# A change to a kernel

A Trainium2 kernel in Tile for eight cores. Each change is traced through the code before it is run; then its result is given, and at the end why.

## The inputs

From the reference program:

~~~python
D_MODEL = 1024
BATCH = 1
SEQ = 1024
DEPTH = 1
GRID_W = 64
CTX_LEN = 256
MIX_WIDTH = D_MODEL
FOURIER_HEAD_DIM = 64
FOURIER_WIDTH = MIX_WIDTH // 4
FOURIER_HEADS = FOURIER_WIDTH // FOURIER_HEAD_DIM
SSD_WIDTH = MIX_WIDTH - FOURIER_WIDTH
SSD_HEAD_DIM = 64
SSD_HEADS = SSD_WIDTH // SSD_HEAD_DIM
SSD_GROUPS = 4
SSD_STATE = 128
GROUP_STATE = SSD_GROUPS * SSD_STATE
CONV_WIDTH = 3
CHUNK = 128
D_FF = 2816
N_MOD = 9
MACARON_WEIGHT = 0.5
EPS = 1e-6
CONV_DIM = GROUP_STATE + SSD_WIDTH + GROUP_STATE
PROJ_WIDTH = FOURIER_WIDTH + SSD_WIDTH + CONV_DIM + 2 * SSD_HEADS
kernel_name = 'hybrid_fourier_ssd_dit_layer'
_drawn_inputs = setup_float32
def setup_float32(seed: int = 0) -> dict:
    key = jax.random.key(0)
    ks = iter(jax.random.split(key, 32))
    f32 = jnp.float32
    L = DEPTH
    def normal(shape, scale=1.0):
        return scale * jax.random.normal(next(ks), shape, f32)
    def gain(shape):
        return 1.0 + 0.1 * jax.random.normal(next(ks), shape, f32)
    d = {}
    d['x'] = normal((BATCH, SEQ, D_MODEL))
    d['c'] = normal((BATCH, D_MODEL))
    d['ctx'] = normal((BATCH, CTX_LEN, D_MODEL))
    d['c_ctx'] = normal((D_MODEL,))
    d['ada_w'] = normal((L, D_MODEL, N_MOD * D_MODEL), D_MODEL ** -0.5)
    d['ada_b'] = normal((L, N_MOD * D_MODEL), 0.02)
    d['ffn1_norm_pre'] = gain((L, D_MODEL))
    d['ffn1_norm_post'] = gain((L, D_MODEL))
    d['ffn1_w_gate'] = normal((L, D_MODEL, D_FF), D_MODEL ** -0.5)
    d['ffn1_w_up'] = normal((L, D_MODEL, D_FF), D_MODEL ** -0.5)
    d['ffn1_w_down'] = normal((L, D_FF, D_MODEL), D_FF ** -0.5)
    d['mix_norm_pre'] = gain((L, D_MODEL))
    d['mix_norm_post'] = gain((L, D_MODEL))
    d['w_in'] = normal((L, D_MODEL, PROJ_WIDTH), D_MODEL ** -0.5)
    d['fourier_w'] = normal((L, FOURIER_HEADS, FOURIER_HEAD_DIM, FOURIER_HEAD_DIM), FOURIER_HEAD_DIM ** -0.5)
    d['conv_w'] = normal((L, CONV_WIDTH, CONV_DIM), CONV_WIDTH ** -0.5)
    d['conv_b'] = normal((L, CONV_DIM), 0.02)
    dt_init = jnp.exp(jax.random.uniform(next(ks), (L, 2, SSD_HEADS), f32, math.log(1e-3), math.log(1e-1)))
    d['dt_bias'] = dt_init + jnp.log(-jnp.expm1(-dt_init))
    d['a_log'] = jnp.log(jax.random.uniform(next(ks), (L, 2, SSD_HEADS), f32, 1.0, 16.0))
    d['d_skip'] = gain((L, SSD_HEADS))
    d['ssd_norm'] = gain((L, SSD_WIDTH))
    d['w_out'] = normal((L, MIX_WIDTH, D_MODEL), MIX_WIDTH ** -0.5)
    d['ffn2_norm_pre'] = gain((L, D_MODEL))
    d['ffn2_norm_post'] = gain((L, D_MODEL))
    d['ffn2_w_gate'] = normal((L, D_MODEL, D_FF), D_MODEL ** -0.5)
    d['ffn2_w_up'] = normal((L, D_MODEL, D_FF), D_MODEL ** -0.5)
    d['ffn2_w_down'] = normal((L, D_FF, D_MODEL), D_FF ** -0.5)
    return d
def setup_float32(seed=0):
    import zlib
    import numpy as np
    out = dict(_drawn_inputs(seed))
    spreads = {}
    factors = {'ctx': 4.456, 'c_ctx': 2.676, 'conv_b': 5.161, 'd_skip': 4.935}
    for name, (base, spread) in spreads.items():
        noise = np.random.default_rng([zlib.crc32(name.encode()), seed]).standard_normal(out[name].shape)
        drawn = base * np.exp(spread * noise) if base else spread * noise
        out[name] = jnp.asarray(drawn.astype(out[name].dtype))
    for name, factor in factors.items():
        out[name] = (out[name] * factor).astype(out[name].dtype)
    return out
def setup_inputs():
    return {k: jnp.asarray(v).astype(jnp.bfloat16) for k, v in setup_float32(0).items()}
~~~

## The kernel

This version passes the check below. Parts that the changes do not touch are left out, as marked.

~~~python
import contextlib
import numpy as np
import ml_dtypes
import concourse.bass as bass
from concourse import mybir
from concourse.libnrt import PhysicalAddress, get_dma_mask_from_physical, logical_to_physical_core_id
BF = mybir.dt.bfloat16
F32 = mybir.dt.float32
ACT = mybir.ActivationFunctionType
ALU = mybir.AluOpType
G8 = [list(range(8))]
ORD = {mybir.EngineType.PE, mybir.EngineType.Activation, mybir.EngineType.DVE, mybir.EngineType.SP}
NX = 130
NCX = 34
NT = NX + NCX
EPS = 1e-6
RING = 20
NEG = -1.0e9
def input_shard_spec():
    r8 = ("core_a", "core_b", "hbm")
    return {"ada_w": (None, r8, None), "c": (None, r8), "c_ctx": (r8,)}
def _to_rank0(arm):
    node = arm.node_id_4 & 1
    base = arm.logical - arm.logical % 8
    ps = arm.pa.phys
    assert logical_to_physical_core_id(arm.logical, node, trn_type="TRN2") == ps
    pd = logical_to_physical_core_id(base, node, trn_type="TRN2")
    mask = get_dma_mask_from_physical(ps, pd)
    return arm.logical % 8, PhysicalAddress.from_phys(pd), mask, bin(mask).count("1")
def _consts():
# ... lines 31 to 46 left out
    for r in range(8):
# ... lines 48 to 67 left out
        after, before = (gt, lt) if fwd else (lt, gt)
# ... lines 69 to 74 left out
        for mm in range(8):
            m[1, :, mm, :, mm] = 0.0
            for jj in range(8):
                src = range(jj) if fwd else range(jj + 1, 8)
                for ii in src:
                    m[0, ii, mm, jj, mm] = 0.0
# ... lines 81 to 85 left out
def kernel(tc, ins, outs):
# ... lines 87 to 100 left out
    ):
        _ms = es.enter_context(tc.manual_schedule(engines=ORD))
        def sb(shape, dt, name, bufs=1, tag=None):
            return ap_.tile(shape, dt, name=name, tag=tag or name, bufs=bufs)
        def ps(shape, name, dt=F32, tag=None, bufs=2):
            return pp.tile(shape, dt, name=name, tag=tag or name, bufs=bufs)
        rows = lambda ap: ap.rearrange("(r p) -> r p", p=128)
        cvec = cp.tile([128, 2], BF, name="cvec")
# ... lines 109 to 113 left out
        wg0, wu0 = (wpool.tile([128, 8, 256], BF, name="wgt", tag="wg", bufs=RING) for _ in range(2))
# ... lines 115 to 117 left out
        pc = cp.tile([128, 2156], BF, name="pc")
        nc.sync.dma_start(out=pc[:, 2048:2156], in_=d_pc[bass.ds(pid, 1), :, 2048:2156].rearrange("o p f -> p (o f)"))
        sh = cp.tile([128, 11 * 128], BF, name="sh")
# ... lines 121 to 127 left out
        v1 = cp.tile([80, 128], BF, name="v1")
        nc.sync.dma_start(out=v1[0:72, :], in_=rows(ins["ada_b"][0]))
        nc.sync.dma_start(out=v1[72:80, :], in_=rows(ins["ffn1_norm_pre"][0]))
        CT = pc[:, 0:2048].rearrange("p (i s l) -> p i s l", i=8, s=2)
        HM = pc[:, 2048:2052]
        SEL = pc[0:64, 2052:2088]
        SMASK = pc[:, 2088:2152]
        CMASK, E0, E1 = pc[:, 2152:2153], pc[0:2, 2153:2154], pc[0:2, 2154:2155]
        v3 = cp.tile([40, 128], BF, name="v3")
        v2 = cp.tile([62, 128], BF, name="v2")
        rowv = cp.tile([128, 1852], BF, name="rowv")
        nc.gpsimd.memset(rowv[:], 0.0)
        scn = cp.tile([16, 192], F32, name="scn")
        fw = cp.tile([128, 2, 128], BF, name="fw")
        nc.gpsimd.memset(fw[:], 0.0)
        def ada_load(t0, nt):
            dst = awx[:, 2048:6144] if t0 == 40 else awb[:, (t0 - 16) * 128:(t0 - 16 + nt) * 128]
            nc.sync.dma_start(out=dst, in_=ins["ada_w"][0][:, t0 * 128:(t0 + nt) * 128])
        late = []
        def small(o, i):
            late.append(lambda: nc.sync.dma_start(out=o, in_=i))
# ... lines 149 to 162 left out
        DEP = mybir.DependencyInfo(mybir.DependencyClass.Sync, mybir.DependencyReason.DATA)
        gate = []
        def stream(out_, in_, depth):
            ins_ = nc.sync.dma_start(out=out_, in_=in_)
            ins_ = getattr(ins_, "ins", ins_)
            if gate:
                tc.add_manual_dep(ins_, gate.pop(), DEP)
            if depth and len(chain) >= depth:
                tc.add_manual_dep(ins_, chain[-depth].name, DEP)
            chain.append(ins_)
        def load_cols(w, c0, width, depth=0):
            t = wpool.tile([128, 8, 256], BF, name="wgt", tag="wg", bufs=RING)
            stream(t[:, :, 0:width], w[:, c0:c0 + width].rearrange("(k p) n -> p k n", p=128), depth)
            return t
        def load_down(w, q, depth=0, blocks=((0, 8), (8, 8), (16, 6))):
            ts = {}
            for f0, n in blocks:
                t = wpool.tile([128, 8, 256], BF, name="wdt", tag="wg", bufs=RING)
                stream(t[:, 0:n, :], w[f0 * 128:(f0 + n) * 128, q * 256:(q + 1) * 256].rearrange("(k p) n -> p k n", p=128), depth)
                ts.update({f0 + k: t[:, k, :] for k in range(n)})
            return ts
        def load_ffn(pre, depth=0, hook=None):
            g, u = [], []
            for i in range(11):
                g.append(load_cols(ins[pre + "_w_gate"][0], i * 256, 256, depth) if i else wg0)
                if hook:
                    hook(2 * i)
                u.append(load_cols(ins[pre + "_w_up"][0], i * 256, 256, depth) if i else wu0)
                if hook:
                    hook(2 * i + 1)
# ... lines 193 to 198 left out
        sc = cp.tile([128, 2], BF, name="sc")
        nc.scalar.activation(sc[:], cvec[:], ACT.Silu)
        mhalf = cp.tile([128, 1], F32, name="mhalf")
        nc.vector.memset(mhalf[:], -0.5)
        onesb = cp.tile([128, 512], BF, name="onesb")
        nc.vector.memset(onesb[:], 1.0)
        ones = onesb[:, 0:128]
        onesm = cp.tile([128, 1], BF, name="onesm")
        nc.vector.memset(onesm[:], 1.0 / 1024.0)
        onesm2 = cp.tile([128, 1], BF, name="onesm2")
        nc.vector.memset(onesm2[:], 2.0 / 1024.0)
        mods = cp.tile([128, 72, 2], F32, name="mods")
        v1t = cp.tile([128, 128], F32, name="v1t")
        v2t = cp.tile([128, 62], F32, name="v2t")
        def ada_part(t0, nt, name, tag, pt=("s", 1)):
            pa = ps([128, 32, 2], "pa", tag=pt[0], bufs=pt[1])
            src = awb if t0 else awx
            t0 = t0 - 16 if t0 else 0
            for t in range(nt):
                nc.tensor.matmul(pa[:, t, :], lhsT=src[:, (t0 + t) * 128:(t0 + t + 1) * 128], rhs=sc[:],
                                 start=True, stop=True, skip_group_check=True)
            mine = cp.tile([128, 2 * nt], F32, name="mine" + name)
            mc = nc.vector.tensor_copy(mine[:], pa[:, 0:nt, :].rearrange("p t v -> p (t v)"))
            allp = sb([128, 8, 2 * nt], F32, "allp" + name, tag=tag)
            with tc.collective(replica_groups=G8, shared_outs=[allp[:]], sems=1) as cc:
                inc = cc.remote_dma_broadcast_einops(allp[:], mine[:], remote_sem=cc.sems[0], repeat="R p f -> S p R f")
                trig = cc.last_trigger
                cc.wait_inc(cc.sems[0], inc, acquire=[allp[:]])
            t0 = t0 + 16 if src is awb else 0
            mv = mods[:, t0:t0 + nt, :]
            def finish(between=None):
                nc.vector.tensor_reduce(out=mv.rearrange("p t v -> p (t v)"), in_=allp[:].rearrange("p r f -> p f r"), axis=mybir.AxisListType.X, op=ALU.add)
                if between:
                    between()
                nc.vector.tensor_tensor(mv, mv, v1t[:, t0:t0 + nt].unsqueeze(2).to_broadcast([128, nt, 2]), op=ALU.add)
            return finish, getattr(mc, "ins", mc)
        def scale_vec(mi, gi, name):
            t = cp.tile([128, 8, 2], F32, name=name)
            nc.vector.scalar_tensor_tensor(t[:], mods[:, mi * 8:mi * 8 + 8, :], 1.0,
                                           v1t[:, gi:gi + 8].unsqueeze(2).to_broadcast([128, 8, 2]),
                                           op0=ALU.add, op1=ALU.mult)
            return t
        def gate_vec(mi, gi, w, name):
            t = cp.tile([128, 8, 2], F32, name=name)
            nc.vector.scalar_tensor_tensor(t[:], mods[:, mi * 8:mi * 8 + 8, :], w,
                                           v1t[:, gi:gi + 8].unsqueeze(2).to_broadcast([128, 8, 2]),
                                           op0=ALU.mult, op1=ALU.mult)
            return t
        fin_a, trig_a = ada_part(0, 16, "a", "gy")
        def hook(i):
            if i == 1:
                gate.append(trig_a.name)
            elif i == 5:
                ada_load(16, 8)
            if i >= 2 and late:
                late.pop(0)()
# ... lines 255 to 260 left out
        nc.vector.scalar_tensor_tensor(junk2[:], xc[:], 1.0, xc[:], op0=ALU.mult, op1=ALU.mult, accum_out=ms0[0:64, 1:2])
        nc.vector.tensor_scalar(ms0[:], ms0[:], 1.0 / 1024.0, EPS, op0=ALU.mult, op1=ALU.add)
        ms0b = sb([128, 2], BF, "ms0b")
        nc.gpsimd.tensor_tensor(ms0b[:], ms0[:], mhalf[:, 0:1].to_broadcast([128, 2]), op=ALU.pow)
        XT = sb([128, 8, NT], BF, "XT", bufs=2, tag="X2")
# ... lines 266 to 285 left out
        def xn_mul(q):
            nc.vector.tensor_tensor(xn0[:, 2 * q:2 * q + 2, :], XT[:, 2 * q:2 * q + 2, :], rb0[:].unsqueeze(1).to_broadcast([128, 2, NT]), op=ALU.mult)
# ... lines 288 to 292 left out
        def ssq_mm(p, sq, k, n):
            m = n // 2
            for b in range(2):
                nc.tensor.matmul(p[0:m, b:b + 1], lhsT=sq[:, k, b * m:b * m + m], rhs=onesm[:],
                                 start=(k == 0 and b == 0), stop=(k == 7), skip_group_check=True)
        def affine_k(h, xn, k, A, bi, groups):
            g = None
            for (c0, c1, v) in groups:
                a, s_ = A[:, k, v:v + 1], mods[:, bi * 8 + k, v:v + 1]
                if v == 1 and k not in (3, 7):
                    g = nc.gpsimd.tensor_scalar(h[:, k, c0:c1], xn[:, k, c0:c1], a, s_, op0=ALU.mult, op1=ALU.add)
                    g = getattr(g, "ins", g)
                elif v == 0 and k % 2 == 0:
                    nc.scalar.activation(h[:, k, c0:c1], xn[:, k, c0:c1], ACT.Identity, scale=a, bias=s_)
                else:
                    nc.vector.tensor_scalar(h[:, k, c0:c1], xn[:, k, c0:c1], a, s_, op0=ALU.mult, op1=ALU.add)
            return g
        def warm(n):
            p = ps([128, 512], "warm", tag="d", bufs=3)
            for _ in range(n):
                nc.tensor.matmul(p[:], lhsT=onesb[:, 0:128], rhs=onesb[:], start=True, stop=True, skip_group_check=True)
        def post_pre(ydts, X, sX, Gt, A, bi, groups, fill):
# ... lines 315 to 319 left out
            def sums(k):
                for j, src in enumerate((sq[:, k, :], prods[:, 0, k, :], prods[:, 1, k, :])):
                    for b in range(2):
                        nc.tensor.matmul(p[0:m, 2 * j + b:2 * j + b + 1], lhsT=src[:, b * m:b * m + m], rhs=(onesm, onesm, onesm2)[j][:],
                                         start=(k == 0 and j == 0 and b == 0), stop=(k == 7), skip_group_check=True)
# ... lines 325 to 334 left out
            sums(7)
            warm(6)
            st6 = sb([82, 6], F32, "st6")
            r12 = sb([82, 4], F32, "r12")
            rb12 = sb([82, 4], BF, "rb12")
            ms = sb([82, 2], F32, "ms", bufs=2)
            nc.vector.tensor_scalar(ms[:], p[0:m, 0:2], EPS, None, op0=ALU.add)
            nc.vector.tensor_copy(st6[:], p[0:m, 0:6])
            nc.gpsimd.tensor_tensor(r12[:, 0:2], ms[:], mhalf[0:m, 0:1].to_broadcast([m, 2]), op=ALU.pow)
            nc.scalar.activation(rb12[:, 0:2], r12[:, 0:2], ACT.Copy)
            t1 = sb([82, 2], F32, "t1")
            for src, dst in ((st6[:, 4:6], t1), (sX, t1)):
                for b in range(2):
                    a_ = st6[:, 2 + b:3 + b] if dst is t1 and src is not sX else t1[:, b:b + 1]
                    nc.vector.scalar_tensor_tensor(t1[:, b:b + 1], a_, r12[:, b:b + 1], src[:, b:b + 1], op0=ALU.mult, op1=ALU.add)
            nc.vector.tensor_scalar(t1[:], t1[:], 0.0, EPS, op0=ALU.max, op1=ALU.add)
            nc.gpsimd.tensor_tensor(rb12[:, 2:4], t1[:], mhalf[0:m, 0:1].to_broadcast([m, 2]), op=ALU.pow)
            rbs = []
# ... lines 353 to 364 left out
            steps = {
                "y": lambda q: nc.vector.tensor_tensor(yg[:, s2[q], :], yg[:, s2[q], :], rbs[0], op=ALU.mult),
                "x": lambda q: nc.vector.tensor_tensor(X2[:, s2[q], :], X[:, s2[q], :], yg[:, s2[q], :], op=ALU.add),
                "n": lambda q: nc.vector.tensor_tensor(xn[:, s2[q], :], X2[:, s2[q], :], rbs[1], op=ALU.mult),
                "h": lambda q: [affine_k(h, xn, k, A, bi, groups) for k in (2 * q, 2 * q + 1)],
# ... lines 370 to 379 left out
        def ffn_up(h, n, gw, uw, between=None, korder=range(8)):
            a = sb([128, 4096], BF, "ffa", tag="A")[:, 0:22 * NT].rearrange("p (f n) -> p f n", f=22)
            for i in range(11):
                pg = ps([128, 2, 256], "pg", tag="g")
                pu = ps([128, 2, 256], "pu", tag="u")
                if i == 0:
                    for j, k in enumerate(korder):
                        for w, p in ((gw[i], pg), (uw[i], pu)):
                            for f in range(2):
                                nc.tensor.matmul(p[:, f, 0:n], lhsT=w[:, k, f * 128:(f + 1) * 128], rhs=h[:, k, 0:n],
                                                 start=(j == 0 and f == 0), stop=(j == 7), skip_group_check=True)
                else:
                    for w, p in ((gw[i], pg), (uw[i], pu)):
                        for f in range(2):
# ... lines 394 to 398 left out
                sg = sb([128, 2, NT], BF, "sg", bufs=2)
                nc.scalar.activation(sg[:, :, 0:n], pg[:, :, 0:n], ACT.Silu)
                nc.vector.tensor_tensor(a[:, 2 * i:2 * i + 2, 0:n], pu[:, :, 0:n], sg[:, :, 0:n], op=ALU.mult)
            return a
        def ffn_down(a, n, dw):
            for q in range(4):
                pys = [ps([128, 512], "py", tag="d", bufs=3) for _ in range(2)]
                for e, f0, f1 in ((0, 0, 16), (1, 0, 16), (0, 16, 22), (1, 16, 22)):
                    for f in range(f0, f1):
                        nc.tensor.matmul(pys[e][:, 0:n], lhsT=dw[q][f][:, e * 128:e * 128 + 128], rhs=a[:, f, 0:n],
                                         start=(f == 0), stop=(f == 21))
                    if f1 == 22:
                        yield pys[e][:, 0:n]
        GR = [(0, NX, 0), (NX, NT, 1)]
        GX = [(0, 128, 0)]
# ... lines 414 to 417 left out
        diag = cp.tile([128, 42, 128], BF, name="diag")
        a24 = cp.tile([128, 48], F32, name="a24")
        dbig = cp.tile([128, 768], BF, name="dbig")
        fm = cp.tile([128, 2, 256], BF, name="fm")
        gb = cp.tile([128, 1024], BF, name="gb")
        sX = cp.tile([82, 2], F32, name="sX")
        E0f = cp.tile([2, 2], F32, name="E0f")
# ... lines 425 to 454 left out
        win = ins["w_in"][0]
        wcol = {}
        def load_win(cols, depth):
            for c0 in cols:
                wcol[c0] = load_cols(win, c0, 24 if c0 == 2816 else 256, depth)
        ada_load(24, 16)
        load_win((2816, 2304), 0)
        nc.sync.dma_start(out=sh[:, 128:1408], in_=d_sh[:, 128:1408])
        g2, u2 = [], []
        def load_gu(i, depth):
            g2.append(load_cols(ins["ffn2_w_gate"][0], i * 256, 256, depth))
            u2.append(load_cols(ins["ffn2_w_up"][0], i * 256, 256, depth))
# ... lines 467 to 471 left out
        minec = cp.tile([128, 64], F32, name="minec")
        def fill0():
            warm(8)
        def fill1():
            pf = ps([128, 2, 256], "pf", tag="d", bufs=3)
            fm_ps.append(pf)
            for pr in range(2):
                nc.tensor.matmul(pf[:, pr, 0:128], lhsT=C2, rhs=fw[:, pr, :], start=True, stop=True, skip_group_check=True)
                nc.tensor.matmul(pf[:, pr, 128:256], lhsT=S2, rhs=fw[:, pr, :], start=True, stop=True, skip_group_check=True)
            warm(3)
        def set_Am():
            nc.vector.scalar_tensor_tensor(Am[:], mods[:, 32:40, :], 1.0, v1t[:, 88:96].unsqueeze(2).to_broadcast([128, 8, 2]),
                                           op0=ALU.add, op1=ALU.mult)
        Am = cp.tile([128, 8, 2], F32, name="Am")
        def fill3():
            f, t = ada_part(24, 16, "d", "gy", ("u", 2))
            later["fin"] = f
            gate.append(t.name)
            load_win((2560,), 0)
            ada_load(40, 32)
            load_win((1536, 1792, 2048), 0)
            load_win((0, 1024, 1280), 2)
        def fill2(X2):
            warm(2)
        XA, h = post_pre(ffn_down(act1, NT, d1), XT, sX, Gt1, Am, 3, GR, (fill0, fill1, fill2, fill3))
        pdt = ps([128, 512], "pdt", tag="s", bufs=1)
# ... lines 498 to 500 left out
        for k in range(8):
            nc.tensor.matmul(pdt[:, 0:24], lhsT=h[:, k, 1:129], rhs=wcol[2816][:, k, 0:24], start=False, stop=(k == 7), skip_group_check=True)
            nc.tensor.matmul(pdt[:, 24:48], lhsT=h[:, k, 35:163], rhs=wcol[2816][:, k, 0:24], start=False, stop=(k == 7), skip_group_check=True)
            for i in range(2):
                for a in range(2):
                    nc.tensor.matmul(pj[i][:, a, 0:NT], lhsT=wcol[2304 + 256 * i][:, k, a * 128:(a + 1) * 128], rhs=h[:, k, 0:NT],
                                     start=(k == 0 and a == 0), stop=(k == 7), skip_group_check=True)
            nc.tensor.transpose(pxa[:, k, :], XA[:, k, 1:129], IDN)
        ut = sb([128, 14, NT], BF, "ut")
        open_pj = []
        def half(a0, a, n, tag="g"):
            if a == 0:
                open_pj.append(ps([128, 2, 256], "pj", tag=tag, bufs=3 if tag == "d" else 2))
            p = open_pj[-1]
            col = 1024 + (a0 + a) * 128
            for k in range(8):
                nc.tensor.matmul(p[:, a, 0:n], lhsT=wcol[col - col % 256][:, k, col % 256:col % 256 + 128], rhs=h[:, k, 0:n],
                                 start=(k == 0), stop=(k == 7), skip_group_check=True)
            if a == 1:
                nc.vector.tensor_copy(ut[:, a0:a0 + 2, 0:n], p[:, :, 0:n])
        def proj(a0, n):
            half(a0, 0, n)
            half(a0, 1, n)
        def mask(t0, t1, ctx):
            for c0, st, m0 in ((0, 129, 0), (130, 33, 2))[0:2 if ctx else 1]:
                nc.vector.tensor_tensor(ut[:, t0:t1, c0:c0 + st + 1:st], ut[:, t0:t1, c0:c0 + st + 1:st],
                                        HM[:, m0:m0 + 2].unsqueeze(1).to_broadcast([128, t1 - t0, 2]), op=ALU.mult)
        def conv_rows(t0, w, win0, m0, brow, dst, tag="u"):
            p = ps([128, 512], "pcv", tag=tag, bufs=3 if tag == "d" else 2)
            nc.tensor.matmul(p[:, 0:w * 128], lhsT=ones, rhs=rowv[:, brow:brow + w * 128],
                             start=True, stop=False, skip_group_check=True)
            for a in range(w):
                for k in range(3):
                    nc.tensor.matmul(p[:, a * 128:(a + 1) * 128], lhsT=ut[:, t0 + a, win0 + k:win0 + k + 128], rhs=diag[:, k * 14 + t0 + a, :],
                                     start=False, stop=(k == 2), skip_group_check=True)
            nc.scalar.activation(dst[m0:128, :], p[m0:128, 0:w * 128], ACT.Silu)
        def conv_cols(t0, brow, dst):
            p = ps([128, 4, 128], "pcv", tag="u")
            for a in range(4):
                nc.tensor.matmul(p[:, a, :], lhsT=rowv[:, brow + a * 128:brow + (a + 1) * 128], rhs=ones,
                                 start=(a == 0), stop=False, skip_group_check=True)
                for k in range(3):
                    nc.tensor.matmul(p[:, a, :], lhsT=diag[:, k * 14 + t0 + a, :], rhs=ut[:, t0 + a, k:k + 128],
                                     start=False, stop=(k == 2), skip_group_check=True)
            nc.scalar.activation(dst[:], p[:], ACT.Silu)
        dtv = sb([128, 48], F32, "dtv")
        tmp = sb([128, 48], F32, "dttmp")
# ... lines 548 to 552 left out
        nc.scalar.activation(tmp[:], tmp[:], ACT.Ln, bias=1.0)
        nc.vector.scalar_tensor_tensor(dtv[:], dtr_[:], 0.0, tmp[:], op0=ALU.max, op1=ALU.add)
        dta = sb([128, 48], BF, "dta")
        nc.vector.tensor_tensor(dta[:], dtv[:], a24[:], op=ALU.mult)
# ... lines 557 to 561 left out
        def decays():
            d3 = dta[:].rearrange("p (b c) -> p b c", b=2)
            o3 = pdc[:, 0:48].rearrange("p (b c) -> p b c", b=2)
            nc.tensor.matmul(pdc[:, 48:96], lhsT=ones, rhs=dta[:], start=True, stop=True, skip_group_check=True)
            nc.tensor.matmul(o3[:, :, 0:12], lhsT=LS, rhs=d3[:, :, 0:12], start=True, stop=True, skip_group_check=True)
            nc.tensor.matmul(o3[:, :, 12:24], lhsT=US, rhs=d3[:, :, 12:24], start=True, stop=True, skip_group_check=True)
            nc.vector.tensor_scalar(lam2[:], pdc[0:2, 48:72], E0f[:, 0:1], None, op0=ALU.mult)
            i = nc.vector.scalar_tensor_tensor(lam2[:], pdc[0:2, 72:96], E0f[:, 1:2], lam2[:], op0=ALU.mult, op1=ALU.add)
            return getattr(i, "ins", i)
        nc.scalar.activation(ut[:, 12:14, :], pj[1][:, :, 0:NT], ACT.Copy)
        half(4, 0, NT, "d")
        half(4, 1, NT)
        pa = ps([128, 32, 2], "pa", tag="u")
        for t in range(32):
# ... lines 576 to 584 left out
        def conv_ctx(t0, n, eng):
            acc = sb([128, 6, 32], F32, "cacc", bufs=2)[:, 0:n, :]
            tmp_ = sb([128, 6, 32], F32, "ctmp", bufs=2)[:, 0:n, :]
            vb = lambda c: v2t[:, c:c + n].unsqueeze(2).to_broadcast([128, n, 32])
            for k in range(3):
                eng.tensor_tensor(tmp_ if k else acc, ut[:, t0:t0 + n, 130 + k:162 + k], vb(14 * k + t0), op=ALU.mult)
                eng.tensor_tensor(acc, acc, tmp_ if k else vb(48 + t0), op=ALU.add)
            return acc
        accb = conv_ctx(10, 4, nc.vector)
# ... lines 594 to 605 left out
        def e_front(u_):
            tri = (U, L)[u_ // 4]
            pe = ps([128, 3, 128], "pe", tag="d", bufs=3)
            for j in range(3):
                nc.tensor.matmul(pe[:, j, :], lhsT=dta[:, u_ * 3 + j:u_ * 3 + j + 1].to_broadcast([128, 128]), rhs=tri,
                                 start=(j == 0), stop=False, skip_group_check=True)
            nc.scalar.activation(Ce[:, u_], pe[:], ACT.Exp)
            return pe
        def e_back(u_, pe):
            ntri, msk = ((NU, MF), (NL, MB))[u_ // 4]
            nc.tensor.matmul(pe[:], lhsT=ntri, rhs=dta[:, u_ * 3:u_ * 3 + 3].unsqueeze(2).to_broadcast([128, 3, 128]),
                             start=False, stop=False, skip_group_check=True)
            nc.tensor.matmul(pe[:], lhsT=IDN, rhs=msk.unsqueeze(1).to_broadcast([128, 3, 128]), start=False, stop=True, skip_group_check=True)
            nc.scalar.activation(Mt[:, u_], pe[:], ACT.Exp)
# ... lines 620 to 625 left out
        def ufhalf(a):
            for k in range(8):
                nc.tensor.matmul(puf[:, a, :], lhsT=wcol[0][:, k, a * 128:(a + 1) * 128], rhs=h[:, k, 1:129],
                                 start=(k == 0), stop=(k == 7), skip_group_check=True)
        prev = None
        for i, u_ in enumerate(order):
# ... lines 632 to 635 left out
            if 1 <= i <= 4:
                half((6, 8)[(i - 1) // 2], (i - 1) % 2, NT)
            elif i >= 5 and i < 7:
                ufhalf(i - 5)
# ... lines 640 to 654 left out
            if i == 6:
                uf = sb([128, 2, 128], BF, "uf")
                psw = ps([128, 3, 64], "psw", tag="s", bufs=1)
                for j in range(3):
                    nc.tensor.matmul(psw[:, j, :], lhsT=la[:, j, :], rhs=scn[:, 128:192], start=True, stop=True, skip_group_check=True)
                nc.vector.tensor_tensor(wm[:], psw[:], SMASK.unsqueeze(1).to_broadcast([128, 3, 64]), op=ALU.add)
                nc.vector.tensor_copy(uf[:], puf[:])
        e_back(*prev)
        nc.scalar.preload_act_table(ACT.Silu)
        xs = sb([128, 768], BF, "xs")
        br = sb([128, 512], BF, "br")
# ... lines 666 to 674 left out
        def scaled(dst, src, m0, vec, b, eng):
            hv = lambda t: t[m0:128, b * 384:(b + 1) * 384].rearrange("p (h e) -> p h e", e=64)
            eng.tensor_tensor(hv(dst), hv(src), vec[m0:128, 6 * b:6 * b + 6].unsqueeze(2).to_broadcast([128 - m0, 6, 64]), op=ALU.mult)
        st_last = [None]
        def state_mm(kind, b, engs):
            bsrc, xsrc = ((brc, xdc), (br, xd))[kind]
            for d in range(2):
# ... lines 682 to 687 left out
                if engs[d] is nc.scalar:
                    nc.scalar.activation(st[kind][:, q:q + 2, :], p[:], ACT.Copy)
                else:
                    st_i = nc.vector.tensor_copy(st[kind][:, q:q + 2, :], p[:])
                    st_last[0] = getattr(st_i, "ins", st_i)
        def row_diag(vec):
            gdg = sb([128, 8, 128], BF, "gdg", tag="sq")
            nc.gpsimd.tensor_tensor(gdg[:], IDN.unsqueeze(1).to_broadcast([128, 8, 128]), vec[:, :, 0:1].to_broadcast([128, 8, 128]), op=ALU.mult)
            return gdg
        def row_of(gdg):
            for hf in range(2):
                pgb = ps([128, 512], "pgb", tag="d", bufs=3)
                nc.tensor.matmul(pgb[:], lhsT=ones, rhs=gdg[:, 4 * hf:4 * hf + 4, :], start=True, stop=True, skip_group_check=True)
                nc.scalar.activation(gb[:, hf * 512:(hf + 1) * 512], pgb[:], ACT.Copy)
        pqa = sb([128, 8, 512], BF, "pqa", tag="A")
# ... lines 703 to 705 left out
        def state_send(kind):
            base = 64 if kind == 0 else 0
            rinc.append(cc.remote_dma_broadcast_einops(rcv[base:base + 64, :, :], st[kind][:], remote_sem=cc.sems[0], rearrange="R (n m) S f -> S (R m) n f", sizes={"m": 8}))
            return getattr(cc.last_trigger, "ins", cc.last_trigger)
        def ctx_rows(c, i0, n):
            p = ps([128, 512], "pcx", tag="u")
            for i in range(n):
                nc.tensor.matmul(p[:, i * 128:(i + 1) * 128], lhsT=c[:, 32 * (i0 + i):32 * (i0 + i) + 128], rhs=IDN, start=True, stop=True, skip_group_check=True)
            return p
        def ctx_scaled(b):
            p = ctx_rows(cact[1], 3 * b, 3)
            for d in range(2):
                v = dec[96:128, 24 + 12 * d + 6 * b:30 + 12 * d + 6 * b].unsqueeze(2).to_broadcast([32, 6, 64])
                nc.vector.tensor_tensor(xdc[d][96:128, b * 384:(b + 1) * 384].rearrange("p (h e) -> p h e", e=64),
                                        p[96:128, 0:384].rearrange("p (h e) -> p h e", e=64), v, op=ALU.mult)
# ... lines 721 to 726 left out
        nc.vector.tensor_copy(xar[:], pxa[:].rearrange("p k r -> p (k r)"))
        nc.scalar.activation(cact[0][:, 96:], accb.rearrange("p t r -> p (t r)"), ACT.Silu)
        conv_rows(10, 4, 0, 0, 1280, br)
        mvc = mods[:, 40:72, :]
        nc.vector.tensor_reduce(out=mvc.rearrange("p t v -> p (t v)"), in_=allc[:].rearrange("p r f -> p f r"), axis=mybir.AxisListType.X, op=ALU.add)
        nc.vector.tensor_tensor(mvc, mvc, v1t[:, 40:72].unsqueeze(2).to_broadcast([128, 32, 2]), op=ALU.add)
        Gtm = gate_vec(5, 96, 1.0, "Gtm")
        A2, Gt2 = scale_vec(7, 104, "A2"), gate_vec(8, 112, 0.5, "Gt2")
        gdg = row_diag(Gtm)
        conv_rows(4, 3, 0, 0, 512, xs[:, 0:384], "d")
        conv_rows(7, 3, 0, 0, 896, xs[:, 384:768], "d")
        proj(0, NX)
        nc.scalar.activation(cact[1][:, 96:], accx.rearrange("p t r -> p (t r)"), ACT.Silu)
        for d in range(2):
            scaled(xd[d], xs, 0, dec[:, 12 * d:12 * d + 12], 0, (nc.vector, nc.gpsimd)[d])
        bt = sb([128, 4, 128], BF, "bt")
        pbt = ps([128, 4, 128], "pbt", dt=BF, tag="u")
        for g in range(4):
            nc.tensor.transpose(pbt[:, g, :], br[:, g * 128:(g + 1) * 128], IDN)
        nc.scalar.activation(bt[:], pbt[:], ACT.Copy)
        p = ctx_rows(cact[0], 0, 4)
        nc.scalar.activation(brc[96:128, :], p[96:128, :], ACT.Copy)
        ctx_scaled(0)
        state_mm(1, 0, (nc.scalar, nc.scalar))
        for d in range(2):
            scaled(xd[d], xs, 0, dec[:, 12 * d:12 * d + 12], 1, (nc.vector, nc.gpsimd)[d])
        ctx_scaled(1)
        proj(2, NX)
        mask(0, 4, False)
        state_mm(0, 0, (nc.scalar, nc.scalar))
        state_mm(1, 1, (nc.scalar, nc.vector))
        trig_x = state_send(1)
        state_mm(0, 1, (nc.scalar, nc.vector))
        trig_c = state_send(0)
        gate.append(st_last[0].name)
        load_gu(0, 0)
        cc.wait_inc(cc.sems[0], sum(rinc), acquire=[rcv[:]])
        cc.wait_inc(cc.sems[1], qinc, acquire=[pqa[:]])
        cm.__exit__(None, None, None)
        for d in range(2):
            for b in range(2):
                scaled(xw[d], xs, 0, dtv[:, 12 * d:12 * d + 12], b, nc.gpsimd)
        xk = sb([128, 768], BF, "xk")
        nc.gpsimd.tensor_tensor(xk[:], xs[:], dbig[:], op=ALU.mult)
        ct = sb([128, 4, 128], BF, "ct")
        conv_cols(0, 0, ct)
        zs = sb([128, 768], BF, "zs")
        def z_half(half):
            pz = ps([128, 512], "pz", tag="u")
            c = half * 512
            for j in range(2 if half == 0 else 1):
                for k in range(8):
                    nc.tensor.matmul(pz[:, j * 256:(j + 1) * 256], lhsT=h[:, k, 1:129], rhs=wcol[256 + c + j * 256][:, k, :],
                                     start=(k == 0), stop=(k == 7), skip_group_check=True)
            wd = 512 if half == 0 else 256
            nc.scalar.activation(zs[:, c:c + wd], pz[:, 0:wd], ACT.Silu)
        pcb = ps([128, 4, 128], "pcb", tag="g")
        for g in range(4):
            nc.tensor.matmul(pcb[:, g, :], lhsT=bt[:, g, :], rhs=ct[:, g, :], start=True, stop=True, skip_group_check=True)
        cb = sb([128, 4, 128], BF, "cb")
        nc.vector.tensor_copy(cb[:], pcb[:])
        def kernel_mul(T, v, us):
            for u_ in us:
                g = u_ % 4
                nc.vector.tensor_tensor(T[:, u_], T[:, u_], v[:, g:g + 1, :].to_broadcast([128, 3, 128]), op=ALU.mult)
        kernel_mul(Mt, cb, order)
        kernel_mul(Ce, ct, order[0:3])
        z_half(0)
        z_half(1)
        hs = sb([128, 8, 3, 64], BF, "hs", tag="st0")
        hprev = sb([128, 8, 192], BF, "hprev", tag="st1")
        for j in range(3):
            p = ps([128, 512], "ph", tag="g")
            for z in range(2):
                nc.tensor.matmul(p[64 * z:64 * z + 64, :], lhsT=wsc[:, j, :], rhs=rcv[:, 8 * z:8 * z + 8, j * 64:(j + 1) * 64],
                                 start=True, stop=True, skip_group_check=True)
            if j == 1:
                nc.vector.tensor_copy(hs[:, :, j, :], p[:].rearrange("p (n e) -> p n e", e=64))
            else:
                hs_i = nc.scalar.activation(hs[:, :, j, :], p[:].rearrange("p (n e) -> p n e", e=64), ACT.Copy)
        kernel_mul(Ce, ct, order[3:])
        with tc.collective(replica_groups=G8, shared_outs=[hprev[:]], sems=1) as cc:
            inc = 0
            for z in range(2):
                inc += cc.remote_dma_broadcast_einops(hprev[64 * z:64 * z + 64, :, :], hs[64 * z:64 * z + 64].rearrange("p n h e -> p (n h e)"),
                                                      remote_sem=cc.sems[0], rearrange="R (S m) (n f) -> S (n m) R f", sizes={"m": 8, "n": 8})
            trig_h = getattr(cc.last_trigger, "ins", cc.last_trigger)
            cc.wait_inc(cc.sems[0], inc, acquire=[hprev[:]])
        jk = sb([128, 512], BF, "jk")
        sxx = sb([128, 2], F32, "sxx")
        for hf in range(2):
            sxx_i = nc.scalar.activation(jk[:], xar[:, hf * 512:(hf + 1) * 512], ACT.Square, scale=1.0 / 32.0, accum_out=sxx[:, hf:hf + 1])
            if hf == 0:
                gate.append(getattr(sxx_i, "ins", sxx_i).name)
        for i in range(1, 11):
            load_gu(i, 0)
        d2 = [load_down(ins["ffn2_w_down"][0], q) for q in range(4)]
        py2 = [ps([128, 512], "pyy", tag="u") for _ in range(2)]
        gy = sb([128, 768], BF, "gy")
        gsq = sb([128, 768], BF, "gsq")
        gss = [sb([128, 2], F32, "gss%d" % b) for b in range(2)]
        yb = sb([128, 768], BF, "yb")
        cat = sb([128, 8, 128], BF, "cat", tag="cat")
        for b in range(2):
            nc.tensor.matmul(py2[b][:, 0:384], lhsT=IDN, rhs=xk[:, b * 384:(b + 1) * 384], start=True, stop=False, skip_group_check=True)
            for hh in range(6):
                hd = b * 6 + hh
                for d in range(2):
                    nc.tensor.matmul(py2[b][:, hh * 64:hh * 64 + 64], lhsT=Mt[:, d * 4 + hd // 3, hd % 3, :], rhs=xw[d][:, hd * 64:hd * 64 + 64],
                                     start=False, stop=False, skip_group_check=True)
        row_of(gdg)
        pfo = ps([128, 2, 128], "pfo", tag="g")
        def fourier(a):
            for i in range(8):
                for s in range(2):
                    nc.tensor.matmul(pfo[:, a, :], lhsT=pqa[:, i, a * 256 + s * 128:a * 256 + (s + 1) * 128], rhs=CT[:, i, s, :],
                                     start=(i == 0 and s == 0), stop=(i == 7 and s == 1), skip_group_check=True)
        fourier(0)
        fourier(1)
        for b in range(2):
            for hh in range(6):
                hd = b * 6 + hh
                for d in range(2):
                    u_ = d * 4 + hd // 3
                    nc.tensor.matmul(py2[b][:, hh * 64:hh * 64 + 64], lhsT=Ce[:, u_, hd % 3, :], rhs=hprev[:, u_, (hd % 3) * 64:(hd % 3) * 64 + 64],
                                     start=False, stop=(d == 1), skip_group_check=True)
        po0 = ps([128, 512], "po", tag="g")
        po1 = [ps([128, 512], "po", tag="u") for _ in range(2)]
        po = [po0[:, 0:256], po0[:, 256:512], po1[0][:, 0:256], po1[1][:, 0:256]]
        def outproj(ks, cs):
            for k in ks:
                for c in cs:
                    nc.tensor.matmul(po[c], lhsT=cat[:, k, :], rhs=wo[c][:, k, :],
                                     start=(k == 0 and c != 1), stop=(k == 7), skip_group_check=True)
        def sq_act(b, g):
            c = slice(g * 192, g * 192 + 192)
            nc.scalar.activation(gsq[:, c], gy[:, c], ACT.Square, accum_out=gss[b][:, g % 2:g % 2 + 1])
        def sq_dve(b, g):
            c = slice(g * 192, g * 192 + 192)
            nc.vector.scalar_tensor_tensor(gsq[:, c], gy[:, c], 1.0, gy[:, c], op0=ALU.mult, op1=ALU.mult, accum_out=gss[b][:, g % 2:g % 2 + 1])
        def gate_mul(b):
            sl = slice(b * 384, b * 384 + 384)
            nc.vector.tensor_tensor(gy[:, sl], py2[b][:, 0:384], zs[:, sl], op=ALU.mult)
        def gstd(b):
            nc.vector.tensor_scalar(gss[b][:], gss[b][:], 1.0 / 192.0, EPS, op0=ALU.mult, op1=ALU.add)
            nc.gpsimd.tensor_tensor(gss[b][:], gss[b][:], mhalf[:, 0:1].to_broadcast([128, 2]), op=ALU.pow)
        def gscale(b):
            for g in (2 * b, 2 * b + 1):
                nc.vector.tensor_scalar(yb[:, g * 192:(g + 1) * 192], gy[:, g * 192:(g + 1) * 192], gss[b][:, g % 2:g % 2 + 1], None, op0=ALU.mult)
        def ytrans(b):
            pyt = ps([128, 3, 128], "pyt", dt=BF, tag="d", bufs=3)
            for t in range(3):
                nc.tensor.transpose(pyt[:, t, :], yb[:, (3 * b + t) * 128:(3 * b + t + 1) * 128], IDN)
            for t in range(3):
                w = v2t[:, 42 + 3 * b + t:43 + 3 * b + t]
                if t == b:
                    nc.vector.tensor_scalar(cat[:, 2 + 3 * b + t, :], pyt[:, t, :], w, None, op0=ALU.mult)
                else:
                    nc.scalar.activation(cat[:, 2 + 3 * b + t, :], pyt[:, t, :], ACT.Copy, scale=w)
        gate_mul(0)
        nc.scalar.activation(cat[:, 0:2, :], pfo[:], ACT.Copy)
        sq_act(0, 0)
        sq_dve(0, 1)
        gate_mul(1)
        gstd(0)
        sq_act(1, 2)
        sq_dve(1, 3)
        gstd(1)
        gscale(0)
        gscale(1)
        outproj(range(0, 2), (0, 1))
        outproj(range(0, 2), (2, 3))
        warm(4)
        ytrans(0)
        warm(2)
        ytrans(1)
        outproj(range(2, 5), (0, 1))
        outproj(range(5, 8), (0, 1))
        outproj(range(2, 8), (2,))
        outproj(range(2, 8), (3,))
        def row_part(parts, i, ms):
            if i == 0:
                nc.vector.tensor_scalar(ms[:], parts[:, 0:1], 1.0 / 1024.0, EPS, op0=ALU.mult, op1=ALU.add)
            else:
                nc.vector.scalar_tensor_tensor(ms[:], parts[:, i:i + 1], 1.0 / 1024.0, ms[:], op0=ALU.mult, op1=ALU.add)
        def row_rstd(ms):
            r = sb([128, 1], F32, "rr", bufs=2)
            i = nc.gpsimd.tensor_tensor(r[:], ms[:], mhalf[:, 0:1], op=ALU.pow)
            later["pow"] = getattr(i, "ins", i)
            return r
        ms1, ms3 = (sb([128, 1], F32, "rms%d" % i) for i in range(2))
        ms2 = [sb([128, 1], F32, "rmt%d" % i) for i in range(3)]
        yrow = sb([128, 1024], BF, "yrow", tag="prc")
        xrow = sb([128, 1024], BF, "xrow")
        q1, qxy, qyy = (sb([128, 3], F32, n) for n in ("q1", "qxy", "qyy"))
        hs2 = [slice(0, 512), slice(512, 1024)]
        pcs = [slice(0, 512), slice(512, 768), slice(768, 1024)]
        pos = [po0[:], po[2], po[3]]
        jd = sb([128, 768], BF, "jd", tag="gsq")
        jk2 = sb([128, 1024], BF, "jk2", tag="orow")
        jsq = [jk[:], jk2[:, 512:768], jk2[:, 768:1024]]
        jyy = [jk2[:, 0:512], jk[:, 0:256], jk[:, 256:512]]
        jxy = [jd[:, 0:512], jd[:, 512:768], jd[:, 0:256]]
        def sq_po(i):
            nc.scalar.activation(jsq[i], pos[i], ACT.Square, accum_out=q1[:, i:i + 1])
        def yg_mul(i):
            nc.vector.tensor_tensor(yrow[:, pcs[i]], pos[i], gb[:, pcs[i]], op=ALU.mult)
        def sums_yx(i):
            nc.scalar.activation(jyy[i], yrow[:, pcs[i]], ACT.Square, scale=1.0 / 32.0, accum_out=qyy[:, i:i + 1])
            nc.vector.scalar_tensor_tensor(jxy[i], xar[:, pcs[i]], 2.0 / 1024.0, yrow[:, pcs[i]], op0=ALU.mult, op1=ALU.mult, accum_out=qxy[:, i:i + 1])
        nc.vector.tensor_scalar(ms2[0][:], sxx[:, 0:1], sxx[:, 1:2], EPS, op0=ALU.add, op1=ALU.add)
        sq_po(0)
        yg_mul(0)
        row_part(q1, 0, ms1)
        sums_yx(0)
        sq_po(1)
        yg_mul(1)
        row_part(q1, 1, ms1)
        sums_yx(1)
        sq_po(2)
        nc.vector.tensor_tensor(ms2[1][:], qxy[:, 0:1], qxy[:, 1:2], op=ALU.add)
        nc.vector.tensor_tensor(ms2[2][:], qyy[:, 0:1], qyy[:, 1:2], op=ALU.add)
        row_part(q1, 2, ms1)
        r1 = row_rstd(ms1)
        yg_mul(2)
        sums_yx(2)
        warm(10)
        nc.vector.tensor_tensor(ms2[1][:], ms2[1][:], qxy[:, 2:3], op=ALU.add)
        nc.vector.tensor_tensor(ms2[2][:], ms2[2][:], qyy[:, 2:3], op=ALU.add)
        nc.vector.scalar_tensor_tensor(ms2[1][:], ms2[2][:], r1[:, 0:1], ms2[1][:], op0=ALU.mult, op1=ALU.add)
        nc.vector.scalar_tensor_tensor(ms2[0][:], ms2[1][:], r1[:, 0:1], ms2[0][:], op0=ALU.mult, op1=ALU.add)
        nc.vector.tensor_scalar(ms2[0][:], ms2[0][:], EPS, None, op0=ALU.max)
        r2 = row_rstd(ms2[0])
        dg = [sb([128, 128], BF, "dg%d" % i) for i in range(2)]
        nc.vector.tensor_scalar(dg[0][:], IDN, r2[:, 0:1], None, op0=ALU.mult)
        nc.vector.tensor_scalar(dg[1][:], IDN, r2[:, 0:1], r1[:, 0:1], op0=ALU.mult, op1=ALU.mult)
        h = sb([128, 8, NT], BF, "h", bufs=1)
        pts = [ps([128, 4, 128], "pxt", tag="d", bufs=3) for _ in range(2)]
        for kb in range(2):
            for i, src in enumerate((xar, yrow)):
              for k in range(4 * kb, 4 * kb + 4):
                nc.tensor.matmul(pts[k // 4][:, k % 4, :], lhsT=src[:, k * 128:(k + 1) * 128], rhs=dg[i][:],
                                 start=(i == 0 and k % 4 == 0), stop=(i == 1), skip_group_check=True)
        for k in range(8):
            a, s_ = A2[:, k, 0:1], mods[:, 48 + k, 0:1]
            if k < 4:
                nc.scalar.activation(h[:, k, 0:128], pts[0][:, k, :], ACT.Identity, scale=a, bias=s_)
            else:
                nc.vector.tensor_scalar(h[:, k, 0:128], pts[1][:, k - 4, :], a, s_, op0=ALU.mult, op1=ALU.add)
        for hf in range(2):
            nc.vector.scalar_tensor_tensor(xrow[:, hs2[hf]], yrow[:, hs2[hf]], r1[:, 0:1], xar[:, hs2[hf]], op0=ALU.mult, op1=ALU.add)
        def between2(i):
            if i == 4:
                with tc.issue_after(later["pow"]):
                    gdg2 = row_diag(Gt2)
                row_of(gdg2)
        act2 = ffn_up(h, 128, g2, u2, between2, (0, 4, 1, 5, 2, 6, 3, 7))
        orow = sb([128, 1024], BF, "orow")
        ogb = [wpool.tile([128, 8, 256], BF, name="og", tag="wg", bufs=RING) for _ in range(4)]
        for o in ogb:
            nc.gpsimd.memset(o[:], 0.0)
        qs = sb([128, 4], F32, "qs")
        jk = sb([128, 256], BF, "jk", tag="gsq")
        for q in range(4):
            py = ps([128, 512], "py", tag="d", bufs=3)
            for f in range(22):
                nc.tensor.matmul(py[:, 0:256], lhsT=act2[:, f, 0:128], rhs=d2[q][f], start=(f == 0), stop=(f == 21))
            nc.scalar.activation(jk[:], py[:, 0:256], ACT.Square, accum_out=qs[:, q:q + 1])
            if q < 3:
                nc.vector.tensor_tensor(yrow[:, q * 256:(q + 1) * 256], py[:, 0:256], gb[:, q * 256:(q + 1) * 256], op=ALU.mult)
            row_part(qs, q, ms3)
        nc.vector.tensor_tensor(yrow[:, 768:1024], py[:, 0:256], gb[:, 768:1024], op=ALU.mult)
        rr = row_rstd(ms3)
        with tc.collective(replica_groups=G8, shared_outs=[o[:] for o in ogb], sems=4) as cc:
            for q in range(4):
                cs = slice(q * 256, (q + 1) * 256)
                nc.vector.scalar_tensor_tensor(orow[:, cs], yrow[:, cs], rr[:, 0:1], xrow[:, cs], op0=ALU.mult, op1=ALU.add)
            for arm in tc.SwitchCoreId([mybir.EngineType.Pool], n=512):
                r, pa0, mask, n = _to_rank0(arm)
# ... lines 1006 to 1014 left out
~~~

## The check

Each version is built for the chip and then run in the instruction-level simulator with its race detector on. The run must end, and the outputs must be finite and agree with the reference within bounds. A version can fail by a data race, a semaphore race, a deadlock, NaN or inf, wrong values, a read of memory that it has not written, or a refusal by the build. The simulator fills memory that was never written with NaN and refuses most reads of bytes that still belong to an earlier tile. Tile gives a tile its slot at its first write; tiles of one tag take their slots in the order in which the code first writes them, while other ready work may be reordered; a deadlock over slots is found when the kernel is built.

## Change 1, to the kernel above

~~~diff
--- before.py
+++ after.py
@@ -771,15 +771,14 @@
         ct = sb([128, 4, 128], BF, "ct")
         conv_cols(0, 0, ct)
         zs = sb([128, 768], BF, "zs")
-        def z_half(half):
-            pz = ps([128, 512], "pz", tag="u")
-            c = half * 512
-            for j in range(2 if half == 0 else 1):
-                for k in range(8):
-                    nc.tensor.matmul(pz[:, j * 256:(j + 1) * 256], lhsT=h[:, k, 1:129], rhs=wcol[256 + c + j * 256][:, k, :],
-                                     start=(k == 0), stop=(k == 7), skip_group_check=True)
-            wd = 512 if half == 0 else 256
-            nc.scalar.activation(zs[:, c:c + wd], pz[:, 0:wd], ACT.Silu)
+        pz = [ps([128, 512], "pz", tag="u") for _ in range(2)]
+        def z_quarter(c):
+            for k in range(8):
+                nc.tensor.matmul(pz[c // 2][:, (c % 2) * 256:(c % 2) * 256 + 256], lhsT=h[:, k, 1:129], rhs=wcol[256 + c * 256][:, k, :],
+                                 start=(k == 0), stop=(k == 7), skip_group_check=True)
+        def z_silu(b, wd):
+            nc.scalar.activation(zs[:, b * 512:b * 512 + wd], pz[b][:, 0:wd], ACT.Silu)
+        z_quarter(0)
         pcb = ps([128, 4, 128], "pcb", tag="g")
         for g in range(4):
             nc.tensor.matmul(pcb[:, g, :], lhsT=bt[:, g, :], rhs=ct[:, g, :], start=True, stop=True, skip_group_check=True)
@@ -791,12 +790,13 @@
                 nc.vector.tensor_tensor(T[:, u_], T[:, u_], v[:, g:g + 1, :].to_broadcast([128, 3, 128]), op=ALU.mult)
         kernel_mul(Mt, cb, order)
         kernel_mul(Ce, ct, order[0:3])
-        z_half(0)
-        z_half(1)
+        z_quarter(1)
+        z_silu(0, 512)
+        z_quarter(2)
         hs = sb([128, 8, 3, 64], BF, "hs", tag="st0")
         hprev = sb([128, 8, 192], BF, "hprev", tag="st1")
         for j in range(3):
-            p = ps([128, 512], "ph", tag="g")
+            p = ps([128, 512], "ph", tag="gdg"[j], bufs=(2, 3, 2)[j])
             for z in range(2):
                 nc.tensor.matmul(p[64 * z:64 * z + 64, :], lhsT=wsc[:, j, :], rhs=rcv[:, 8 * z:8 * z + 8, j * 64:(j + 1) * 64],
                                  start=True, stop=True, skip_group_check=True)
@@ -804,6 +804,7 @@
                 nc.vector.tensor_copy(hs[:, :, j, :], p[:].rearrange("p (n e) -> p n e", e=64))
             else:
                 hs_i = nc.scalar.activation(hs[:, :, j, :], p[:].rearrange("p (n e) -> p n e", e=64), ACT.Copy)
+        z_silu(1, 256)
         kernel_mul(Ce, ct, order[3:])
         with tc.collective(replica_groups=G8, shared_outs=[hprev[:]], sems=1) as cc:
             inc = 0
@@ -896,9 +897,9 @@
         gscale(1)
         outproj(range(0, 2), (0, 1))
         outproj(range(0, 2), (2, 3))
-        warm(4)
+        warm(2)
         ytrans(0)
-        warm(2)
+        warm(1)
         ytrans(1)
         outproj(range(2, 5), (0, 1))
         outproj(range(5, 8), (0, 1))
@@ -931,26 +932,28 @@
             nc.scalar.activation(jsq[i], pos[i], ACT.Square, accum_out=q1[:, i:i + 1])
         def yg_mul(i):
             nc.vector.tensor_tensor(yrow[:, pcs[i]], pos[i], gb[:, pcs[i]], op=ALU.mult)
-        def sums_yx(i):
+        nc.vector.tensor_scalar(ms2[0][:], sxx[:, 0:1], sxx[:, 1:2], EPS, op0=ALU.add, op1=ALU.add)
+        def sum_yy(i):
             nc.scalar.activation(jyy[i], yrow[:, pcs[i]], ACT.Square, scale=1.0 / 32.0, accum_out=qyy[:, i:i + 1])
+        def sum_xy(i):
             nc.vector.scalar_tensor_tensor(jxy[i], xar[:, pcs[i]], 2.0 / 1024.0, yrow[:, pcs[i]], op0=ALU.mult, op1=ALU.mult, accum_out=qxy[:, i:i + 1])
-        nc.vector.tensor_scalar(ms2[0][:], sxx[:, 0:1], sxx[:, 1:2], EPS, op0=ALU.add, op1=ALU.add)
-        sq_po(0)
+        for i in range(3):
+            sq_po(i)
+        for i in range(3):
+            sum_yy(i)
         yg_mul(0)
         row_part(q1, 0, ms1)
-        sums_yx(0)
-        sq_po(1)
+        sum_xy(0)
+        row_part(q1, 1, ms1)
         yg_mul(1)
-        row_part(q1, 1, ms1)
-        sums_yx(1)
-        sq_po(2)
+        row_part(q1, 2, ms1)
+        yg_mul(2)
+        r1 = row_rstd(ms1)
+        sum_xy(1)
+        sum_xy(2)
+        warm(13)
         nc.vector.tensor_tensor(ms2[1][:], qxy[:, 0:1], qxy[:, 1:2], op=ALU.add)
         nc.vector.tensor_tensor(ms2[2][:], qyy[:, 0:1], qyy[:, 1:2], op=ALU.add)
-        row_part(q1, 2, ms1)
-        r1 = row_rstd(ms1)
-        yg_mul(2)
-        sums_yx(2)
-        warm(10)
         nc.vector.tensor_tensor(ms2[1][:], ms2[1][:], qxy[:, 2:3], op=ALU.add)
         nc.vector.tensor_tensor(ms2[2][:], ms2[2][:], qyy[:, 2:3], op=ALU.add)
         nc.vector.scalar_tensor_tensor(ms2[1][:], ms2[2][:], r1[:, 0:1], ms2[1][:], op0=ALU.mult, op1=ALU.add)
~~~

### Trace

1. The diff, hunk by hunk.
   - z: `z_half` becomes `z_quarter(c)` and `z_silu(b, wd)` over a list `pz` of two PSUM tiles, tag "u".
   - z: `z_quarter(0)` moves ahead of `pcb`, and quarters 1 and 2 come after the first `kernel_mul` calls.
   - `ph` takes tags "g", "d", "g" with bufs 2, 3, 2. `z_silu(1, 256)` goes after the `ph` loop.
   - The `warm` counts near `ytrans` go from 4 and 2 to 2 and 1.
   - `sums_yx` splits into `sum_yy` (ScalarE) and `sum_xy` (VectorE). The calls to `sq_po`, `yg_mul`, `row_part` and `row_rstd` are reordered, and `warm(10)` becomes `warm(13)`. Buffers: `yrow` (tag "prc"), `jk`, `jk2`, `jd`, `q1`, `qyy`, `qxy`, `ms1`, `ms2`.

2. z indices. Before, half 0 had c = 0 and used `wcol[256]` and `wcol[512]`; half 1 had c = 512, so 256 + 512 = 768. Now `wcol[256 + c * 256]` gives 256, 512, 768 for c = 0, 1, 2. The columns are `pz[0][0:256]`, `pz[0][256:512]`, `pz[1][0:256]`. `z_silu(0, 512)` writes `zs[:, 0:512]` and `z_silu(1, 256)` writes `zs[:, 512:768]`. The coverage is the same 768 columns, all written before `gate_mul` reads them in the code.

3. z accumulation. Can the `start=True` of quarter 1 harm quarter 0, which shares a 2 KiB bank? The Trainium skill's page on PSUM says that such a matmul clears the bits of the whole bank but leaves the data. Quarter 0 has run k = 0 to 7 before quarter 1 starts on the in-order PE, so no later accumulation into columns 0:256 is due. `pcb` lies in a tile of tag "g", hence another bank. The data of quarter 0 survive until `z_silu(0, 512)`.

4. Slots of tag "u", two of them. `conv_cols(0, 0, ct)` takes one; its reader is the Silu into `ct`. `pz[0]` is first written at `z_quarter(0)`, and `pz[1]` at `z_quarter(2)`. `pz[1]` needs the slot of the `conv_cols` tile, whose reader was issued before. The next "u" tiles are the `py2` pair, first written after both `z_silu` calls in the code. `z_silu(1, 256)` waits on `z_quarter(2)`, already ahead on PE, so no cycle forms.

5. `ph` tags. `"gdg"[j]` is the string "gdg" indexed, giving "g", "d", "g"; the tile variable `gdg` is not involved. The tag "g" tiles are `pcb`, `ph` 0, `ph` 2. `pcb` is read by the copy into `cb`, which precedes them in the code. `ph` 0 takes the other slot, and `ph` 2 takes whichever is released. The "d" tile has three slots, whose earlier users `pe` and the `xs` conv tiles have readers earlier in the code. The shape [128, 512] F32 is one bank, as in other "d" tiles. ScalarE reads `ph` 0 and 2, VectorE reads `ph` 1; all legal for PSUM.

6. `warm` counts. `warm` makes a "d" tile and writes values that no printed line reads. Fewer or more matmuls inside one call change no data, and each call still takes one slot. That hunk, and `warm(13)`, close here.

7. The last hunk, names first. `sum_yy` and `sum_xy` are defined after `jyy`, `jxy`, `qyy`, `qxy`, `xar` exist. `ms2[0]` is written from `sxx` as before. `sq_po(0..2)` read `pos[i]`, finished by `outproj`, and write `q1[:, 0:3]`. The scratch areas are `jsq` = `jk[0:512]`, `jk2[512:768]`, `jk2[768:1024]` and `jyy` = `jk2[0:512]`, `jk[0:256]`, `jk[256:512]`. The only overlap is `jsq[0]` with `jyy[1]` and `jyy[2]`, both written by ScalarE and read by nothing printed.

8. Who writes `yrow` before `sum_yy` reads it? The creation is `yrow = sb([128, 1024], BF, "yrow", tag="prc")`. Between it and the first loop no printed line writes it. The new order is:
   - `for i in range(3): sq_po(i)`
   - `for i in range(3): sum_yy(i)`
   - then `yg_mul(0)`, and later `yg_mul(1)` and `yg_mul(2)`.

   By hand: `sum_yy(0)` reads `yrow[:, 0:512]`, `sum_yy(1)` reads `yrow[:, 512:768]`, `sum_yy(2)` reads `yrow[:, 768:1024]`. The only producers are `nc.vector.tensor_tensor(yrow[:, pcs[i]], pos[i], gb[:, pcs[i]], ...)` inside `yg_mul`, traced after all three reads.

9. Could the schedule still put the writes first? Dependencies are taken from the order of the trace: a read traced before the write becomes write-after-read, so `yg_mul(0)` is held behind `sum_yy(0)`, not the reverse. ScalarE is also in `ORD`, so its order follows the code. Before the change, each `sums_yx(i)` followed `yg_mul(i)`, which gave the read-after-write edge. That edge is gone for the three `sum_yy` reads. `sum_xy(0)` follows `yg_mul(0)`, and `sum_xy(1)` and `sum_xy(2)` follow `yg_mul(1)` and `yg_mul(2)`, so those stay sound.

10. What the bytes hold. A tile gets its slot at its first write, and `yrow` has had none when `sum_yy(0)` is issued. Tag "prc" names a slot whose other users are not printed; if an earlier tile held it, the bytes are that tile's, and if not, they were never written. Both are reads of bytes that `yrow` does not own. If such a read were to go through, `qyy` would be wrong or NaN and would reach `r2` through `ms2[2]`, `ms2[1]` and `ms2[0]`. The read itself comes earlier.

11. The rest of the hunk. `row_part(q1, 0..2, ms1)` runs in order 0, 1, 2 after all `sq_po`, and `row_rstd(ms1)` follows part 2. `jxy[2]` = `jd[0:256]` overlaps `jxy[0]`, same engine, never read. The `ms2[1]` and `ms2[2]` sums follow all `sum_xy`. No second fault appears.

12. Weighing. The z and `ph` changes close on slots, banks and indices. The fault in steps 8 to 10 is certain on every schedule, since trace order puts the `yrow` reads before its first write. It should be met at `sum_yy(0)` as a read of memory not written or still another tile's. A refusal at build, or NaN downstream, are less likely labels for the same fault.

Verdict before the run: it reads memory that it has not written, or goes out of bounds (chance of passing: 2 in 100).

### Result

The version read memory that it had not written, or went out of bounds.

~~~text
concourse.bass_interp.WorkerFailure: Worker process crashed during simulation: 1 (exit code 1), 2 (exit code 1), 3 (exit code 1), 4 (exit code 1), 6 (exit code 1), 7 (exit code 1), 8 (exit code 1)
Worker 1 raised RuntimeError: Attempt to read data for sbuf tensor yrow_2098 (id: 219) accessed memory that's potentially conflicting with
- allc_1339 (line 104, id: 129)
(The other workers' errors are in this exception's `raised`, and on stderr.)
~~~

## Trying a fix

Steps 8 to 10 found it. Worker 1's message names `yrow_2098` (id 219) as the tile read, and `allc_1339` (id 129, line 104, the `return` in `sb`) as the conflicting tile. The `sum_yy` loop must follow `yg_mul(2)` and precede the `qyy` sums.

~~~diff
--- before.py
+++ after.py
@@ -940,6 +940,4 @@
         for i in range(3):
             sq_po(i)
-        for i in range(3):
-            sum_yy(i)
         yg_mul(0)
         row_part(q1, 0, ms1)
@@ -949,4 +947,6 @@
         row_part(q1, 2, ms1)
         yg_mul(2)
+        for i in range(3):
+            sum_yy(i)
         r1 = row_rstd(ms1)
         sum_xy(1)
~~~

All three `yg_mul` calls now precede the three `sum_yy` reads, so each read waits for its write, and `qyy` is complete before `ms2[2]`. ScalarE still runs all `sq_po` before all `sum_yy`, and VectorE keeps its changed order, so no waiting cycle appears. No tile, slot or count is added. The remaining risk is a later fault that the crash hid; the z and `ph` hunks were already built and passed in simulation up to this read on the reporting worker. Chance of passing: 93 in 100.

The patched version passed the check.

The pass confirms that the `yrow` reads were the fault and that this version holds no second one that the check sees; the patched version was not run on a chip. It cures the fault: each `sum_yy(i)` now follows its own `yg_mul(i)` in the trace. ScalarE and VectorE each keep the order that the change gave them, so nothing is given up. No hunk was tested alone.

## Why change 1 failed

Tile's dependencies follow the traced order, and a tile gets its slot at its first write. A read traced ahead of that write has no edge that holds it behind the write, so it can meet bytes that an earlier tile still owns, and the stated check refuses most such reads, this one among them. Before the change, `sums_yx(i)` came after `yg_mul(i)` for every piece, and that placement protected it.

On a chip nothing stops the read: the squares would come from old bytes, accumulate into `qyy`, and reach `ms2[2]`, `ms2[1]`, `ms2[0]` and `r2`, giving wrong output (not run; from the code).

The trace in hindsight. The verdict before the run was right, by the true cause. Step 8 decided it. Step 10 left open whether the bytes were unwritten or another tile's; the message points to another tile's. That step rested on left-out lines for the tag's earlier user, and said so.

Step 4 says more than the printed code proves: "The next "u" tiles are the `py2` pair" holds, but "`pz[1]` needs the slot of the `conv_cols` tile" presumes which of the two slots is freed. The code shows only that the Silu into `ct` and `z_silu(0, 512)`, which read the `conv_cols` tile and `pz[0]`, are both traced before `z_quarter(2)`; that is enough for the step's conclusion. Step 5 presumes likewise in "`ph` 0 takes the other slot", and its list of tag "g" tiles is too short: `pg`, `pj`, `pfo` and `po0` use that tag too. Its earlier users of tag "d" are incomplete as well: `py`, `pf`, a `pj` tile and the `warm` tiles also come before `ph` 1. Step 8's "The only producers" leaves out the four writes of `yrow` from `py` near the end, three in the loop over `q` and one just after it, which are traced later still and change nothing. The rechecked counts hold: `wcol` 256, 512, 768; `zs` 768 columns; `yrow` pieces 512, 256, 256. The patched version keeps the z and `ph` changes and passed, so the conclusions of those steps stand.

To carry over. When a fused helper is split and its halves are regrouped into loops, check for each half that the writer of every tile it reads is still traced before it, above all the tile's first write.
